# A change to a kernel

A Trainium2 kernel in Tile. Each change is traced through the code before it is run; then its result is given, and at the end why.

## The inputs

From the reference program:

~~~python
D_MODEL = 1024
BATCH = 1
SEQ = 256
DEPTH = 2
N_MEM = 256
N_MIXERS = 2
N_S5 = (DEPTH + 1) // 2
N_RET = DEPTH // 2
S5_GROUP = 16
S5_GROUPS = D_MODEL // S5_GROUP
S5_STATE = 64
DT_MIN = 1e-3
DT_MAX = 1e-1
RET_HEADS = 4
RET_QK_DIM = D_MODEL // RET_HEADS
RET_V_DIM = 2 * RET_QK_DIM
RET_VALUE_WIDTH = RET_HEADS * RET_V_DIM
RET_IN_WIDTH = 2 * D_MODEL + 2 * RET_VALUE_WIDTH
RET_CHUNK = 128
ROPE_BASE = 10000.0
XATTN_HEADS = 4
XATTN_DIM = D_MODEL // XATTN_HEADS
D_FF = 2816
MACARON_WEIGHT = 0.5
EPS = 1e-6
kernel_name = "hybrid_s5_retention_macaron_memxattn"
~~~

The reference program's inputs, by name, type and shape:

~~~text
x: float32 [1, 256, 1024]
mem: float32 [1, 256, 1024]
positions: int32 [1, 256]
norm_gains: float32 [2, 4, 1024]
mem_norm: float32 [1024]
final_norm: float32 [1024]
ffn1_w_in: float32 [2, 1024, 5632]
ffn1_w_out: float32 [2, 2816, 1024]
ffn2_w_in: float32 [2, 1024, 5632]
ffn2_w_out: float32 [2, 2816, 1024]
s5_lam_re: float32 [1, 64, 64]
s5_lam_im: float32 [1, 64, 64]
s5_log_dt: float32 [1, 64]
s5_b_re: float32 [1, 64, 64, 16]
s5_b_im: float32 [1, 64, 64, 16]
s5_c_re: float32 [1, 64, 16, 64]
s5_c_im: float32 [1, 64, 16, 64]
s5_d: float32 [1, 1024]
s5_w_glu: float32 [1, 1024, 2048]
ret_w_in: float32 [1, 1024, 6144]
ret_w_out: float32 [1, 2048, 1024]
xattn_w_q: float32 [2, 1024, 1024]
xattn_w_kv: float32 [2, 1024, 2048]
xattn_w_o: float32 [2, 1024, 1024]
~~~

## The kernel

This version passes the check below. Parts that the changes do not touch are left out, as marked.

~~~python
from contextlib import ExitStack
import numpy as np
import concourse.bass as bass
import concourse.tile as tile
from concourse import mybir
from concourse.masks import make_identity
from concourse._compat import with_exitstack
F32 = mybir.dt.float32
F32R = mybir.dt.float32r
BF16 = mybir.dt.bfloat16
I32 = mybir.dt.int32
AF = mybir.ActivationFunctionType
ALU = mybir.AluOpType
AX = mybir.AxisListType
P = 128
D = 1024
SEQ = 256
DFF = 2816
NB = DFF // 256
KFF = DFF // 128
# ... lines 21 to 30 left out
class Stream:
    def __init__(self, nc, raw_pool, w_pool, plan):
        self.nc, self.raw_pool, self.w_pool, self.plan = nc, raw_pool, w_pool, plan
        self.n_dma = self.n_split = self.n_get = 0
        self.raw, self.parts = {}, {}
        self.raw_open, self.w_open = [], []
        self.index = {c[0]: i for i, c in enumerate(plan)}
        self.t = 0.0
        self.eta, self.last_eta = {}, 0.0
        self.limit = None
        self.held = None
        self.cap = RAW_BUFS
        self.frozen = False
    def pump(self, splits=99, upto=-1):
        while True:
            moved = False
            if self.n_dma < len(self.plan) and len(self.raw_open) < self.cap and not self.frozen:
                key, src, dims, split = self.plan[self.n_dma]
                t = self.raw_pool.tile([P, 1024], F32, tag="raw", name="raw")
# ... lines 50 to 59 left out
                self.raw[self.n_dma] = t
                self.last_eta = max(self.last_eta, self.t) + 1.5
                self.eta[self.n_dma] = self.last_eta + 2.2
                self.raw_open.append(self.n_dma)
                self.n_dma += 1
                moved = True
            if self.n_split < self.n_dma:
# ... lines 67 to 70 left out
                elif len(self.w_open) < W_BUFS and splits > 0 and (i <= upto or self.t >= self.eta[i]) \
                        and (i <= upto or self.limit is None or i < self.index[self.limit]):
                    splits -= 1
                    hi = self.w_pool.tile([P, 1024], F32R, tag="wh", name="wh")
                    lo = self.w_pool.tile([P, 1024], F32R, tag="wl", name="wl")
                    raw = self.raw.pop(i)
                    self.nc.scalar.copy(hi, raw)
                    if self.held is None:
                        self.nc.vector.tensor_sub(lo, raw, hi.bitcast(F32))
                    else:
                        self.held.append((lo, raw, hi))
                    self.raw_open.remove(i)
                    self.parts[i] = (hi, lo)
                    self.w_open.append(i)
# ... lines 85 to 89 left out
        self.held = []
    def release(self, n=99):
        for lo, raw, hi in self.held[:n]:
            self.nc.vector.tensor_sub(lo, raw, hi.bitcast(F32))
        self.held = self.held[n:] if n < 99 else None
    def other(self, us):
        self.last_eta = max(self.last_eta, self.t) + us
    def get(self, key):
        i = self.index[key]
        if self.n_split <= i:
            self.pump(upto=i)
        assert i < (self.n_split if self.plan[i][3] else self.n_dma), (key, self.plan[self.n_split][0])
        return self.parts[i] if self.plan[i][3] else self.raw[i]
    def tick(self):
        self.pump(1)
    def done(self, key):
        i = self.index[key]
        if self.plan[i][3]:
            del self.parts[i]
            self.w_open.remove(i)
        else:
            del self.raw[i]
# ... lines 112 to 118 stand in the diff
    nc = tc.nc
    pe, act, dve, pool = nc.tensor, nc.scalar, nc.vector, nc.gpsimd
    cpool = ctx.enter_context(tc.tile_pool(name="cpool", bufs=1))
    big = ctx.enter_context(tc.tile_pool(name="big", bufs=1))
    raw_pool = ctx.enter_context(tc.tile_pool(name="rawp", bufs=RAW_BUFS))
    w_pool = ctx.enter_context(tc.tile_pool(name="wp", bufs=W_BUFS))
    sm = ctx.enter_context(tc.tile_pool(name="sm", bufs=2))
# ... lines 126 to 128 left out
    def acc(name="acc"):
        return ps_acc.tile([P, 512], F32, tag="acc", name=name)
# ... lines 131 to 137 left out
    def plan_in(key, w, width):
        v = w.rearrange("(k p) (s f) -> p k s f", p=P, s=2)
        for b in range(width // 256):
            for c in range(4):
                plan.append(((key, b, c), v[:, 2 * c:2 * c + 2, :, b * 256:(b + 1) * 256], (2, 2, 256), True))
    def plan_cols(key, w, c0, n, kk):
        v = w.rearrange("(k p) f -> p k f", p=P)
        for c in range(8 // kk):
            plan.append(((key, c), v[:, kk * c:kk * c + kk, c0:c0 + n], (kk, n), True))
    def plan_rows(key, w, order=None):
        for k in order or range(w.shape[0] // P):
            plan.append(((key, k), w[k * P:(k + 1) * P, :], (1024,), True))
# ... lines 150 to 153 left out
    def plan_kv(l, unit):
        w = I["xattn_w_kv"][l]
        if unit < 4:
            plan_cols(("kv", l, unit), w, unit * 256, 256, 4)
        else:
            plan_cols(("kv", l, unit), w, D + (unit - 4) * 512, 512, 2)
    def plan_tab(name, tab, q):
        plan.append(((name, q), tab[q], (1024,), False))
# ... lines 162 to 175 left out
    plan_in("glu", I["s5_w_glu"][0], D)
# ... lines 177 to 180 left out
    for h in range(4):
        plan_cols(("rv", h), rw, 2 * D + h * 512, 512, 2)
    for h in range(4):
        plan_cols(("rq", h), rw, h * 256, 256, 4)
        plan_cols(("rk", h), rw, D + h * 256, 256, 4)
    for h in range(4):
        plan_cols(("rg", h), rw, 4 * D + h * 512, 512, 2)
# ... lines 188 to 196 left out
    x = big.tile([P, 2, D], F32, tag="x", name="x")
    def mm(o, a, b, start, stop):
        ws.t += 0.216 if b.free_size() > 256 else 0.109
        pe.matmul(o, lhsT=a, rhs=b, start=start, stop=stop)
# ... lines 201 to 206 left out
    def run(o, pairs, first=True, last=True):
        n = len(pairs)
        for i, (a, b) in enumerate(pairs):
            mm(o, a, b, first and i == 0, last and i == n - 1)
    bg = []
    def bg_step():
        while bg:
            try:
                next(bg[0])
                return
            except StopIteration:
                bg.pop(0)
    def bg_flush():
        while bg:
            bg_step()
    rstd = {}
    def rsqrt(ms, n, name, more=None):
# ... lines 224 to 226 left out
        if more is None:
# ... lines 228 to 232 left out
    def mean_sq(src, ss):
        junk = sm.tile([P, D], BF16, tag="junk", name="junk", bufs=1)
        act.activation(junk[:, 0:src.shape[-1]], src, AF.Square, scale=1.0 / 32.0, accum_out=ss)
    def ssq(src, parts=1):
        ss = sm.tile([P, 2], F32, tag="ss", name="ss", bufs=4)
        for i in range(parts):
            n = D // parts
# ... lines 240 to 243 left out
    def transposes(src, g, xt, tt, halves=(0, 1)):
        split_all(xt, turned(src, g, tt, halves))
    def turned(src, g, tt, halves=(0, 1)):
        tmps = []
        for half in halves:
# ... lines 249 to 252 left out
            tmp = sm.tile([P, 4, P], F32, tag="t512", name="t512", bufs=2)
            gb = g[:, half * 4:half * 4 + 4].unsqueeze(2).to_broadcast([P, 4, P])
            dve.tensor_tensor(out=tmp, in0=pt, in1=gb, op=ALU.mult)
            tmps.append((tmp, (slice(None), slice(half * 4, half * 4 + 4), slice(tt * P, tt * P + P))))
        return tmps
    def split_all(xt, tmps):
# ... lines 259 to 266 stand in the diff
    class Norm:
        def __init__(self, n):
            self.n = n
            self.xt = None
            self.r = {}
            self.done = set()
        def stat(self, tt):
            self.r[tt] = ssq(x[:, tt, :], 1 + tt)
        def T(self, tt):
            if self.xt is None:
                self.xt = new_xt()
            if tt not in self.done:
                self.done.add(tt)
                transposes(x[:, tt, :], gain(self.n), self.xt, tt)
    def out_proj(keys, lhs, c, nxt, mids=None, tail=TAIL, tmids=None, rest=()):
        banks = [[acc() for _ in range(2)] for _ in range(2)]
        n = len(keys)
        def part(i, tt, halves=(0, 1)):
            wh, wl = ws.get(keys[i])
            a, b = lhs(i, tt)
            for h in halves:
                w = slice(h * 512, h * 512 + 512)
                o = banks[tt][h]
                mm(o, a, wh[:, w], i == 0, False)
                mm(o, a, wl[:, w], False, False)
                mm(o, b, wh[:, w], False, i == n - 1)
        def add(tt, h):
            o = x[:, tt, h * 512:(h + 1) * 512]
            dve.scalar_tensor_tensor(out=o, in0=banks[tt][h], scalar=c, in1=o, op0=ALU.mult, op1=ALU.add)
# ... lines 296 to 315 left out
        nxt.stat(0)
# ... lines 317 to 320 left out
        nxt.T(0)
# ... lines 322 to 329 left out
        nxt.stat(1)
    def glu_blocks(key, nblk, xt, evac, nrm=None, between=None, after=None, order=None, quiet=False, mid=None, banks=None):
        for b in range(nblk):
            for tt in range(2):
                bank = banks[tt] if banks and b == 0 else acc()
                if b == 0 and banks:
                    ws.tick()
                    ws.tick()
                elif b == 0:
                    kts = list(order or range(8))
                    wp = {kt: [w[:, kt % 2 * 512:kt % 2 * 512 + 512] for w in ws.get(key(b, kt // 2))] for kt in kts}
                    st = {kt: [t[:, kt, tt * P:tt * P + P] for t in (xt.hi, xt.lo)] for kt in kts}
                    run(bank, [(st[kt][0], wp[kt][0]) for kt in kts], True, False)
                    run(bank, [(st[kt][0], wp[kt][1]) for kt in kts], False, False)
                    late = [(st[kt][1], wp[kt][0]) for kt in kts]
                else:
                    for c in range(4):
                        wh, wl = ws.get(key(b, c))
                        for k in range(2):
                            kt = 2 * c + k
                            a, lo = (t[:, kt, tt * P:tt * P + P] for t in (xt.hi, xt.lo))
                            w = slice(k * 512, k * 512 + 512)
                            mm(bank, a, wh[:, w], kt == 0, False)
                            mm(bank, a, wl[:, w], False, False)
                            mm(bank, lo, wh[:, w], False, kt == 7)
                        if tt == 1:
                            ws.done(key(b, c))
# ... lines 357 to 362 left out
                if b == 0 and not banks:
                    if tt == 0 and nrm is not None:
                        nrm.T(1)
# ... lines 366 to 368 left out
                    if tt == 1:
                        for c in range(4):
                            ws.done(key(b, c))
# ... lines 372 to 374 left out
                evac(b, tt, bank)
                if after:
                    after(b, tt)
# ... lines 378 to 385 stand in the diff
            s = sm.tile([P, 256], F32, tag="s256", name="s256", bufs=2)
            act.activation(s, bank[:, 0:256], AF.Silu, scale=r)
            h = sm.tile([P, 256], F32, tag="h256", name="h256", bufs=4)
            dve.scalar_tensor_tensor(out=h, in0=bank[:, 256:512], scalar=r, in1=s, op0=ALU.mult, op1=ALU.mult)
            hs[b, tt] = h
        def hT_block(b):
# ... lines 392 to 395 left out
            split(hT.hi[:, 2 * b:2 * b + 2, :], hT.lo[:, 2 * b:2 * b + 2, :], pt)
# ... lines 397 to 400 left out
        glu_blocks(lambda b, c: (("in", l, w), b, c), NB, xt, evac, nrm, between, banks=banks)
# ... lines 402 to 405 left out
            pre_out()
        mids[4] = last_block
        out_proj([(("out", l, w), k) for k in range(KFF)],
# ... lines 409 to 423 stand in the diff
        yield
        pt = ptb()
        tr(pt[:, 0:8], gm, ident[0:8, 0:8])
        dve.tensor_copy(gain(8), pt[:, 0:8])
        out.append(new_mem())
        mem_t = out[0]
        rs = [ssq(raw[:, tt, :]) for tt in range(2)]
        yield
        for tt in range(2):
            act.activation(raw[:, tt, :], raw[:, tt, :], AF.Copy, scale=rs[tt])
        yield
        for tt in range(2):
# ... lines 436 to 460 stand in the diff
            for c in range(4):
                wh, wl = (w.rearrange("p (k f) -> p k f", k=2) for w in ws.get((("kv", l, u), c)))
                for k in range(2):
                    kt = 2 * c + k
                    for m in range(2):
                        t = slice(m * P, m * P + P)
                        mm(banks[m], mem_t.hi[:, kt, t], wh[:, k], kt == 0, False)
                        mm(banks[m], mem_t.hi[:, kt, t], wl[:, k], False, False)
                        mm(banks[m], mem_t.lo[:, kt, t], wh[:, k], False, kt == 7)
                    ws.tick()
                    if kt < 7:
                        yield
                ws.done((("kv", l, u), c))
            f = slice((u - 4) * 512, (u - 4) * 512 + 512)
            for m in range(2):
                split(v_view(kv.hi)[:, m, f], v_view(kv.lo)[:, m, f], banks[m])
        yield
    s5c = {}
    def s5_tables():
# ... lines 480 to 486 stand in the diff
        pool.dma_start(out=ldt, in_=I["s5_log_dt"][0].rearrange("(a b) -> a b", b=2))
        braw = big.tile([P, 2, 32, 16], F32, tag="Yh", name="braw")
        craw = big.tile([P, 2, 8, 2, 64], F32, tag="Yl", name="craw")
        dq = sm.tile([8, 4, 32], F32, tag="dq", name="dq", bufs=1)
        pool.dma_start(out=dq, in_=I["s5_d"][0].rearrange("(j q e) -> q j e", j=4, q=8))
        yield
        e32 = sm.tile([32, 2, 64], F32, tag="t512", name="e32", bufs=2)
        dve.tensor_copy(e32, ldt.unsqueeze(2).to_broadcast([32, 2, 64]))
        pt = ptb()
        tr(pt[:, 0:32], lam[:, 0], ident[0:32, 0:32])
        tr(pt[:, 32:64], lam[:, 1], ident[0:32, 0:32])
        tr(pt[:, 64:96], e32.rearrange("p a b -> p (a b)"), ident[0:32, 0:32])
        dve.tensor_copy(sc[:, 0:3].rearrange("p a b -> p (a b)"), pt[:, 0:96])
        yield
        act.activation(V["dt"], V["ldt"], AF.Exp)
        dve.tensor_mul(V["t0"], V["lr"], V["dt"])
        yield
        act.activation(V["mag"], V["t0"], AF.Exp)
        dve.tensor_mul(V["th"], V["li"], V["dt"])
        yield
# ... lines 507 to 518 left out
        yield
        load(1)
        yield
        load(2)
        yield from reduce_angle(V["th"], V["k"])
        yield
        act.activation(V["s"], V["th"], AF.Sin)
        act.activation(V["c"], V["th"], AF.Sin, scale=0.5)
        yield
        load(3)
        half_cos(V["c"])
        dve.tensor_mul(V["ar"], V["mag"], V["c"])
        dve.tensor_mul(V["ai"], V["mag"], V["s"])
        dve.tensor_scalar_sub(V["nr"], V["ar"], 1.0)
        dve.tensor_mul(V["t0"], V["lr"], V["lr"])
        dve.tensor_mul(V["t1"], V["li"], V["li"])
        dve.tensor_add(V["den"], V["t0"], V["t1"])
        dve.reciprocal(V["den"], V["den"])
        dve.tensor_mul(V["t0"], V["nr"], V["lr"])
        dve.tensor_mul(V["t1"], V["ai"], V["li"])
        dve.tensor_add(V["zr"], V["t0"], V["t1"])
        dve.tensor_mul(V["zr"], V["zr"], V["den"])
        yield
        load(4)
        yield
        load(5)
        dve.tensor_mul(V["t0"], V["ai"], V["lr"])
        dve.tensor_mul(V["t1"], V["nr"], V["li"])
        dve.tensor_sub(V["zi"], V["t0"], V["t1"])
        dve.tensor_mul(V["zi"], V["zi"], V["den"])
        yield
# ... lines 550 to 553 left out
        dve.tensor_copy(pw[:, 0, 1], V["ar"])
        dve.tensor_copy(pw[:, 1, 1], V["ai"])
# ... lines 556 to 559 left out
        for n in (1, 2, 4):
            t = [sm.tile([P, 4, 32], F32, tag="t512", name="tp", bufs=2)[:, 0:n] for _ in range(2)]
            a = [pw[:, c, n:n + 1].to_broadcast([P, n, 32]) for c in range(2)]
            for part in range(2):
                halves(dve, pw[:, :, n + 1:2 * n + 1], a, [pw[:, c, 1:n + 1] for c in range(2)], t, part)
            if n == 2:
                yield
        load(7)
        a8 = cpool.tile([P, 2, 8, 2, 4], F32, tag="a8", name="a8")
        p8 = [pw[:, c, 8].rearrange("p (j q) -> p q j", q=8) for c in range(2)]
        dve.tensor_copy(a8[:, 0, :, 0], p8[0])
        dve.tensor_copy(a8[:, 0, :, 1], p8[0])
        dve.tensor_scalar_mul(a8[:, 1, :, 0], p8[1], -1.0)
# ... lines 573 to 579 stand in the diff
        halves(dve, B, z, [braw[:, 0], braw[:, 1]], t, 0)
        yield
        halves(dve, B, z, [braw[:, 0], braw[:, 1]], t, 1)
        E16 = sm.tile([P, 16], F32, tag="E16", name="E16", bufs=1)
# ... lines 584 to 588 left out
        yield
        for c in range(2):
            act.copy(craw[:, c, :, 1], craw[:, c, :, 0])
        yield
        Cb = big.tile([P, 2, 32, 2, 16], F32, tag="W1", name="Cb")
        pool.memset(Cb.rearrange("p a b c d -> p (a b c d)"), 0.0)
        yield
        for c in range(2):
            for b in range(2):
                pt = acc("tp").rearrange("p (t r) -> p t r", t=4)
                for i in range(4):
                    tr(pt[:, i], craw[:, c, 4 * b + i].rearrange("p m s -> p (m s)"), ident)
                for g in range(2):
                    sl = slice(64 * g, 64 * g + 64)
                    src = pt[sl].rearrange("p t (r g h) -> p (t r) g h", g=2, h=16)[:, :, g]
                    d = CT[sl, c, 16 * b:16 * b + 16]
                    if c == 0:
                        act.copy(d, src)
                    else:
# ... lines 608 to 614 stand in the diff
        s5c["pad"] = pad = [sm.tile([P, 15, 16], F32, tag=f"pad{i}", name="pad", bufs=1) for i in range(2)]
        for i in range(2):
            pool.memset(pad[i], 0.0)
        pwq = pw.rearrange("p c n (j q) -> p c n j q", q=8)
        Bq = B.rearrange("p c (j q) h -> p c j q h", q=8)
        Cq = CT.rearrange("p c (j q) h -> p c j q h", q=8)
        full = [P, 4, 8, 16]
        def vrev(q, part):
            a = [pwq[:, c, 0:8, :, q][:, ::-1].rearrange("p n j -> p j n").unsqueeze(3).to_broadcast(full) for c in range(2)]
            b = [Bq[:, c, :, q].unsqueeze(2).to_broadcast(full) for c in range(2)]
            t = [sm.tile(full, F32, tag="t512", name="tv", bufs=2) for _ in range(2)]
            halves(dve, Vr2[:, q % 2], a, b, t, part)
        def ca(q, part):
            o = sY[:, 1].rearrange("p (c j t h) -> p c j t h", c=2, j=4, t=8)
            a = [pwq[:, c, 1:9, :, q].rearrange("p n j -> p j n").unsqueeze(3).to_broadcast(full) for c in range(2)]
            b = [Cq[:, c, :, q].unsqueeze(2).to_broadcast(full) for c in range(2)]
            t = [sm.tile(full, F32, tag="t512", name="tca", bufs=2) for _ in range(2)]
# ... lines 632 to 634 left out
        def vt(q, b):
            pt = acc("tp").rearrange("p (a e) -> p a e", a=4)
            for i in range(4):
                tr(pt[:, i], Vr2[:, q % 2, i % 2, 2 * b + i // 2].rearrange("p s h -> p (s h)"), ident)
            o = Yl[:, q] if q < 2 else sY[:, 0]
            act.copy(o[:, 512 * b:512 * b + 512], pt.rearrange("p a e -> p (a e)"))
            if b and q >= 2:
                pool.dma_start(out=tabV[q], in_=sY[:, 0])
        def kernels(q):
            Vr, pd = Vr2[:, q % 2], pads[q // 4][:, q % 4]
            pt = acc("tp")
# ... lines 646 to 649 left out
            act.copy(pd, pt[:, 0:P].rearrange("p (s h) -> p s h", h=16))
            dve.scalar_tensor_tensor(out=pd[:, 7], in0=E16, scalar=dT[:, q:q + 1], in1=pd[:, 7], op0=ALU.mult, op1=ALU.add)
        for part in range(2):
            vrev(0, part)
            yield
        for q in range(8):
# ... lines 656 to 658 left out
            yield
# ... lines 660 to 663 left out
            yield
            for part in range(2):
                ca(q, part)
                yield
    def reduce_angle(th, k):
        dve.tensor_scalar(k, th, 1.0 / TWO_PI, MAGIC, op0=ALU.mult, op1=ALU.add)
        dve.tensor_scalar_sub(k, k, MAGIC)
        yield
        for c in (C1, C2, C3):
            dve.scalar_tensor_tensor(out=th, in0=k, scalar=-c, in1=th, op0=ALU.mult, op1=ALU.add)
        yield
        dve.tensor_scalar(th, th, PI, -PI, op0=ALU.min, op1=ALU.max)
    def half_cos(c):
        dve.tensor_mul(c, c, c)
        dve.tensor_scalar(c, c, -2.0, 1.0, op0=ALU.mult, op1=ALU.add)
    class S5In:
# ... lines 680 to 686 stand in the diff
            for q in range(2, 4):
                nc.sync.dma_start(out=self.tabs[q], in_=tabV[q])
# ... lines 689 to 695 stand in the diff
                q = act if (tt, h) == (1, 0) else nc.sync
                q.dma_start(out=xn_d[tt][h].rearrange("j t f -> t j f"), in_=self.xn[:, tt, f].rearrange("t (j f) -> t j f", j=2))
            for h in range(2):
                p = 64 * tt + 32 * h
                nc.sync.dma_start(out=self.xc[p:p + 32], in_=xn_d[tt][h].rearrange("j (c s) f -> (j c) s f", s=8))
# ... lines 701 to 703 left out
        def T(self, tt):
            pass
    def s5(si, kv, fill, nxt):
# ... lines 707 to 712 left out
        def local_table(q):
            if not L2:
                L = big.tile([P, 2, 1024], F32, tag="Yh", name="L2")
                L2.extend([L[:, 0], L[:, 1]])
            pd, L = s5c["pad"][q % 2], L2[q % 2]
            pool.tensor_copy(pd[:, 0:8], s5c["pads"][q // 4][:, q % 4])
            lv = L.rearrange("p (g t h) -> p t g h", g=8, t=8)
            for b in range(2):
                pt = ptb().rearrange("p (t e) -> p t e", t=4)
                for i in range(4):
                    t = 4 * b + i
                    tr(pt[:, i], pd[:, 7 - t:15 - t].rearrange("p s h -> p (s h)"), ident)
                act.copy(lv[:, 4 * b:4 * b + 4], pt.rearrange("p t (g h) -> p t g h", h=16))
# ... lines 726 to 732 stand in the diff
        for b in range(4):
            pt = ptb().rearrange("p (g e) -> p g e", g=4)
            for i in range(4):
# ... lines 736 to 742 stand in the diff
                q = 2 * b + ql
                t = tv[q] if q < 4 else tab("tabV", q)
                vt = t.rearrange("p (j c g s) -> p j c g s", j=4, c=2, g=2)
                for g in range(2):
                    for j in range(4):
                        small(bank[32 * j:32 * j + 32, ql, :, g], U[:, 2 * q + g, 32 * j:32 * j + 32], vt[:, j, :, g], ql == 0 and g == 0, ql == 1 and g == 1, (0, 32 * j))
                if q >= 4:
# ... lines 750 to 756 stand in the diff
            for i in range(4):
                q, c = 2 * b + i // 2, i % 2
                tr(pt[:, P * i:P * i + P], vc[:, q, c].rearrange("p g s -> p (g s)"), ident)
            alt[b % 2](S[:, 1:32, 16 * b:16 * b + 16], pt.rearrange("p (e c) -> p c e", c=32)[:, 0:31])
        a8 = s5c["a8"]
        Sq = S.rearrange("p n (q c j) -> p n q c j", q=8, c=2)
        def scan():
            for n in range(2, 32):
# ... lines 765 to 770 left out
                yield
        sc = scan()
        late = [0.0]
        def adv(us):
            late[0] += us
            while late[0] > 0:
                late[0] -= 1.2
                next(sc, None)
        ws.limit = ("glu", 0, 0)
        ybank = {}
        for qh in range(2):
            for g in range(2):
                ybank[qh, g] = acc("y").rearrange("p (q e) -> p q e", q=4)
            for ql in range(4):
                q = 4 * qh + ql
# ... lines 786 to 794 left out
                for g in range(2):
                    for j in range(4):
                        small(ybank[qh, g][32 * j:32 * j + 32, ql], U[:, 2 * q + g, 32 * j:32 * j + 32],
                              lv[:, j, g], ql == 0, False, (0, 32 * j))
                if q == 1:
                    Y2 = big.tile([P, 2, 1024], F32, tag="Yl", name="ytab")
                    for i, t in enumerate([Y2[:, 0], Y2[:, 1]] + [t[:, 4096:5120].bitcast(F32) for t in (kv.hi, kv.lo)]):
                        nc.sync.dma_start(out=t, in_=tabC[i])
                        tC[i] = t
        Y2 = big.tile([P, 2, 1024], F32, tag="Yh", name="ytab")
# ... lines 805 to 807 left out
        tC[6] = [t[:, 5120:].bitcast(F32) for t in (kv.hi, kv.lo)]
        for c in range(2):
            nc.sync.dma_start(out=tC[6][c], in_=tabC[6][:, 512 * c:512 * c + 512])
        while fill(1.3, keep=3):
# ... lines 812 to 818 stand in the diff
            if not yT:
                yT.extend(big.tile([P, 8, SEQ], F32R, tag=t, name="yT") for t in ("Yh", "Yl"))
            for b in range(2):
                pt = acc("yt").rearrange("p (t e) -> p t e", t=4)
                for i in range(4):
                    tr(pt[:, i], yg[:, 4 * b + i, hf * P:hf * P + P], ident)
                src = pt.rearrange("p t (j c) -> p t j c", j=4)
                o = [t.rearrange("p (j a) (c t) -> p a t j c", a=2, t=8)[:, hf, 4 * b:4 * b + 4] for t in yT]
                split(o[0], o[1], src)
        def carry(q):
            qh, ql = q // 4, q % 4
# ... lines 830 to 833 left out
            for c in range(2):
                for j in range(4):
                    for g in range(2):
                        sl = slice(64 * g, 64 * g + 64)
                        small(ybank[qh, g][32 * j:32 * j + 32, ql], S[sl, :, (q * 2 + c) * 4 + j], ct[c][sl, j], False, ql == 3 and c == 1, (64 * g, 32 * j))
            if q == 7:
                ws.done(("tabC", q))
        def gelu(qh):
            for g in range(2):
                act.activation(ygv[:, g, 4 * qh:4 * qh + 4], ybank[qh, g].rearrange("p q (t h) -> p q t h", h=16),
# ... lines 844 to 861 left out
        yT = XT(*yT)
        def evac(b, tt, bank):
# ... lines 864 to 866 left out
            dve.tensor_tensor(out=h, in0=bank[:, 0:256], in1=s, op=ALU.mult)
            o = x[:, tt, b * 256:b * 256 + 256]
            dve.tensor_add(o, o, h)
            if b == 3:
                nxt.stat(tt)
        def between(b):
            if b == 3:
                nxt.T(0)
                return True
        glu_blocks(lambda b, c: ("glu", b, c), 4, yT, evac, None, between, order=[0, 2, 4, 6, 1, 3, 5, 7], quiet=True)
    def cross_attention(l, nrm, kv, filler, nxt):
        for i, _ in enumerate(filler):
# ... lines 879 to 888 stand in the diff
            def evac(b, tt, bank):
                act.copy(Qf[:, tt], bank)
            glu_blocks(lambda b, c: (("q", l, 0), c), 1, nrm.xt, evac, nrm, mid=lambda: turn_q(0))
            for tt in range(2):
                dve.tensor_scalar_mul(sc[:, tt:tt + 1], nrm.r[tt], 1.0 / 16.0)
        def turn_q(tt):
            pt = ptb().rearrange("p (k t) -> p k t", k=4)
            for k in range(4):
                tr(pt[:, k], Qf[:, tt, k * P:k * P + P], ident)
            for h in range(2):
# ... lines 899 to 918 stand in the diff
            mx = sm.tile([P, 2], F32, tag="xmx", name="xmx", bufs=2)
            nb = sm.tile([P, 2], F32, tag="xnb", name="xnb", bufs=2)
            su = sm.tile([P, 2], F32, tag="xsu", name="xsu", bufs=2)
            dve.tensor_reduce(mx, bank, axis=AX.X, op=ALU.max)
            dve.scalar_tensor_tensor(out=nb, in0=mx, scalar=-1.0, in1=sc, op0=ALU.mult, op1=ALU.mult)
            if mid:
                mid()
            p = sm.tile([P, 2, 256], F32, tag="t512", name="prob", bufs=2)
# ... lines 927 to 933 left out
        def turn(h):
            p = prob.pop(h)
            pt = ptb().rearrange("p (m t) -> p m t", m=2)
            for m in range(2):
                for tt in range(2):
                    tr(pt[:, m, tt * P:tt * P + P], p[:, tt, m * P:m * P + P], ident)
# ... lines 940 to 953 stand in the diff
        warm = sm.tile([P, 1], F32, tag="xw", name="xw", bufs=1)
        act.activation(warm, neghalf[:, 0:1], AF.Exp)
        scores(0)
        q_out(2, b2)
# ... lines 958 to 962 left out
        values(0)
        ws.tick()
        scores(3)
# ... lines 966 to 972 stand in the diff
        W = big.tile([P, 1792], F32, tag="W1", name="rope")
        dm = W[:, 0:1024].rearrange("p (h i) -> p h i", h=4)
        cs = W[:, 1024:1792].rearrange("p (c t) -> p c t", c=3)
        pi = sm.tile([P, SEQ], I32, tag="s256", name="pos", bufs=2)
# ... lines 977 to 980 left out
        rope["dm"], rope["cs"] = dm, cs
        yield
        dve.tensor_copy(cs[:, 2], pi)
        dve.tensor_scalar_mul(cs[:, 2], cs[:, 2], fr)
        k = sm.tile([P, SEQ], F32, tag="t512", name="kk", bufs=2)
        yield from reduce_angle(cs[:, 2], k)
        act.activation(cs[:, 0], cs[:, 2], AF.Sin, scale=0.5)
        act.activation(cs[:, 2], cs[:, 2], AF.Sin)
        yield
        half_cos(cs[:, 0])
        dve.tensor_scalar_mul(cs[:, 1], cs[:, 2], -1.0)
        yield
# ... lines 993 to 1003 stand in the diff
            dve.scalar_tensor_tensor(out=v[1][:, tt, b], in0=bank, scalar=nrm.r[tt], in1=v[0][:, tt, b].bitcast(F32),
                                     op0=ALU.mult, op1=ALU.subtract)
        wide = []
        def after_v(b, tt):
            if (b, tt) == (0, 1):
                for t in range(2):
                    wide.append(sm.tile([P, P], F32, tag="h256", name="rb", bufs=4))
                    dve.tensor_copy(wide[t], nrm.r[t].to_broadcast([P, P]))
        def between_v(b):
            if b == 1:
                pt = ptb().rearrange("p (a t) -> p a t", a=2)
                for t in range(2):
                    tr(pt[:, 0, t * P:t * P + P], wide[t], ident)
                dve.tensor_tensor(out=cs, in0=cs, in1=pt[:, 0].unsqueeze(1).to_broadcast([P, 3, SEQ]), op=ALU.mult)
                return True
# ... lines 1019 to 1042 stand in the diff
            split(pr[0][:, h % 2], pr[1][:, h % 2], s)
        def values(h):
            ph, pl = pr[0][:, h % 2], pr[1][:, h % 2]
            mv = sm.tile([P, 2, 2], F32, tag="bmv", name="bmv", bufs=2)
            banks = []
            for it in range(2):
                bank = acc("rv")
                pairs = []
                for j in range(it + 1):
                    c = slice(it * P, it * P + P) if j == 0 else slice(256, 384)
                    pairs += [(ph[:, c], v[0][:, j, h]), (ph[:, c], v[1][:, j, h]), (pl[:, c], v[0][:, j, h])]
# ... lines 1054 to 1057 left out
                banks.append(bank)
            r = rsqrt(mv[:, :, 1], 2, "grs")
            nb = sm.tile([P, 2], F32, tag="gnb", name="gnb", bufs=2)
            for it in range(2):
                pool.tensor_scalar(out=nb[:, it:it + 1], in0=mv[:, it, 0:1], scalar1=r[:, it:it + 1], scalar2=-1.0,
                                   op0=ALU.mult, op1=ALU.mult)
            def apply():
                for it in range(2):
                    act.activation(o[it][:, h], banks[it], AF.Identity, scale=r[:, it:it + 1], bias=nb[:, it:it + 1])
            return apply
        qk(0)
        qk(1)
        scores(0)
        qk(2)
# ... lines 1072 to 1074 left out
        qk(3)
# ... lines 1076 to 1078 left out
        yT = []
        def evac_g(b, tt, bank):
            s = sm.tile([P, 512], F32, tag="t512", name="sgate", bufs=2)
            act.activation(s, bank, AF.Silu, scale=nrm.r[tt])
# ... lines 1083 to 1089 stand in the diff
                    tr(pt[:, k], o[tt][:, h, k * P:k * P + P], ident)
                sl = (slice(None), slice(4 * h, 4 * h + 4), slice(tt * P, tt * P + P))
                split(yT[0][sl], yT[1][sl], pt)
        def between_g(b):
# ... lines 1094 to 1102 left out
        glu_blocks(lambda b, c: (("rg", b), c), 4, xt, evac_g, None, between_g, after_g)
        if pre_out:
            pre_out()
        out_proj([("ro", k) for k in range(16)],
                 lambda i, tt: (yT[0][:, i, tt * P:tt * P + P], yT[1][:, i, tt * P:tt * P + P]), 1.0, nxt,
                 {1: lambda: turn(3)})
    class Final:
        def __init__(self):
            self.gb = big.tile([P, D], F32, tag="W1", name="fb")
            pool.dma_start(out=self.gb, in_=I["final_norm"].partition_broadcast(P))
        def stat(self, tt):
            y = big.tile([P, D], F32, tag=("Yh", "Yl")[tt], name="fin")
            r = ssq(x[:, tt, :], 1 + tt)
            dve.tensor_mul(y, x[:, tt, :], self.gb)
            for h, q in enumerate((nc.sync, act)):
# ... lines 1118 to 1123 left out
        def T(self, tt):
            pass
    class Later:
        def __init__(self, make):
            self.make, self.obj = make, None
        def get(self):
            if self.obj is None:
# ... lines 1131 to 1136 left out
    with tc.manual_schedule():
        make_identity(nc, ident)
        warm = sm.tile([P, 512], BF16, tag="t512", name="warm", bufs=2)
# ... lines 1140 to 1155 left out
        next(tabs)
        wb = acc("warm")
        def spin(n):
            for i in range(n):
                mm(wb, warm[:, 0:P], warm, True, True)
# ... lines 1161 to 1165 left out
        n0.xt = new_xt()
        n0.done = {0, 1}
        banks = [acc() for _ in range(2)]
        stage = [0, 0]
        first = ("in", 0, 1)
        def part(tt, c, *kinds):
            for kind in kinds:
                a, b = {"hh": (0, 0), "lh": (1, 0), "hl": (0, 1)}[kind]
                w = ws.get((first, 0, c))[b]
                for k in range(2):
                    mm(banks[tt], (n0.xt.hi, n0.xt.lo)[a][:, 2 * c + k, tt * P:tt * P + P], w[:, k * 512:k * 512 + 512],
                       stage[tt] == 0, stage[tt] == 23)
                    stage[tt] += 1
        def high(tmp):
            for t, sl in tmp:
                act.copy(n0.xt.hi[sl], t)
        def low(tmp):
            for t, sl in tmp:
                dve.tensor_sub(n0.xt.lo[sl], t, n0.xt.hi[sl].bitcast(F32))
# ... lines 1185 to 1190 left out
        low(t0)
# ... lines 1192 to 1196 left out
        low(t1)
# ... lines 1198 to 1210 left out
        low(t0)
# ... lines 1212 to 1216 left out
        next(tabs)
        ws.get((first, 1, 1))
        next(tabs)
        n0.stat(0)
        ws.get((first, 1, 2))
        next(tabs)
# ... lines 1223 to 1227 left out
        bg.append(tabs)
        mem_t = []
        def mem_start():
            steps = mem_steps(mem_t)
            next(steps)
            bg.append(steps)
        si = Later(S5In)
        ffn(0, 1, n0, si, mem_start, banks)
        bg_flush()
        kv = new_kv()
# ... lines 1238 to 1262 left out
        kv = new_kv()
# ... lines 1264 to 1287 left out
    I = {n[3:]: nc.dram_tensor(n, a.shape, mybir.dt.from_np(a.dtype), kind="ExternalInput").ap() for n, a in arrays.items()}
# ... lines 1289 to 1293 left out
~~~

## The check

Each version is built for the chip and then run in the instruction-level simulator with its race detector on. The run must end, and the outputs must be finite and agree with the reference within bounds. A version can fail by a data race, a semaphore race, a deadlock, NaN or inf, wrong values, a read of memory that it has not written, or a refusal by the build. The simulator fills memory that was never written with NaN and refuses most reads of bytes that still belong to an earlier tile. Tile gives a tile its slot at its first write; tiles of one tag take their slots in the order in which the code first writes them, while other ready work may be reordered; a deadlock over slots is found when the kernel is built.

## Change 1, to the kernel above

~~~diff
--- before.py
+++ after.py
@@ -112,7 +112,10 @@
             self.raw_open.remove(i)
         self.pump(0)
 class XT:
-    def __init__(self, hi, lo):
+    def __init__(self, hi, lo=None):
+        self.both = None
+        if lo is None:
+            self.both, hi, lo = hi, hi[:, 0], hi[:, 1]
         self.hi, self.lo = hi, lo
 @with_exitstack
 def tile_trunk(ctx: ExitStack, tc: tile.TileContext, I: dict, out: bass.AP):
@@ -259,8 +262,7 @@
         for tmp, sl in tmps:
             split(xt.hi[sl], xt.lo[sl], tmp)
     def new_xt():
-        return XT(big.tile([P, 8, SEQ], F32R, tag="xTh", name="xTh"),
-                  big.tile([P, 8, SEQ], F32R, tag="xTl", name="xTl"))
+        return XT(big.tile([P, 2, 8, SEQ], F32R, tag="xT", name="xT"))
     def split(hi, lo, src, scale=None):
         act.copy(hi, src)
         dve.tensor_sub(lo, src, hi.bitcast(F32))
@@ -378,8 +380,7 @@
                 bg_step()
     def ffn(l, w, nrm, nxt, pre_out=None, banks=None):
         xt = nrm.xt
-        hT = XT(big.tile([P, KFF, SEQ], F32R, tag="A", name="hTh"),
-                big.tile([P, KFF, SEQ], F32R, tag="B", name="hTl"))
+        hT = XT(big.tile([P, 2, KFF, SEQ], F32R, tag="AB", name="hT"))
         hs = {}
         def evac(b, tt, bank):
             r = nrm.r[tt]
@@ -409,15 +410,18 @@
                  lambda i, tt: (hT.hi[:, i, tt * P:tt * P + P], hT.lo[:, i, tt * P:tt * P + P]),
                  0.5, nxt, mids)
     def new_kv():
-        return XT(big.tile([P, 5632], F32R, tag="A", name="kvh"), big.tile([P, 5632], F32R, tag="B", name="kvl"))
+        return XT(big.tile([P, 2, 5632], F32R, tag="AB", name="kv"))
     def k_view(t):
         return t[:, 0:2048].rearrange("p (k m) -> p k m", k=8)
+    def k_both(kv):
+        return kv.both[:, :, 0:2048].rearrange("p c (k m) -> p c k m", k=8)
     def v_view(t):
         return t[:, 2048:4096].rearrange("p (m f) -> p m f", m=2)
     def new_mem():
-        return XT(big.tile([P, 8, SEQ], F32R, tag="Mh", name="memh"), big.tile([P, 8, SEQ], F32R, tag="Ml", name="meml"))
+        return XT(big.tile([P, 2, 8, SEQ], F32R, tag="M", name="mem"))
     def mem_steps(out):
-        raw = big.tile([P, 2, D], F32, tag="xTl", name="mem_raw")
+        s5c["pair"] = pair = big.tile([P, 2, 2048], F32, tag="xT", name="s5pair")
+        raw = pair[:, 1].rearrange("p (t f) -> p t f", t=2)
         nc.sync.dma_start(out=raw, in_=I["mem"][0].rearrange("(t p) f -> p t f", p=P))
         gm = sm.tile([8, P], F32, tag="s256", name="gm", bufs=2)
         nc.sync.dma_start(out=gm, in_=I["mem_norm"].rearrange("(k p) -> k p", p=P))
@@ -436,25 +440,36 @@
             for half in range(2):
                 transposes(raw[:, tt, :], gain(8), mem_t, tt, (half,))
                 yield
-    def by_weights(key, xt, bank, ticks=True):
+    def by_weights(key, xt, ticks=True):
+        banks = [acc("bw").rearrange("p (c t) -> p c t", c=2) for _ in range(2)]
         for c in range(2):
             wh, wl = (w.rearrange("p (k f) -> p k f", k=4) for w in ws.get((key, c)))
             for k in range(4):
                 kt = 4 * c + k
                 for m in range(2):
                     f = slice(m * P, m * P + P)
-                    mm(bank[:, m], wh[:, k, f], xt.hi[:, kt], kt == 0 and m == 0, False)
-                    mm(bank[:, m], wh[:, k, f], xt.lo[:, kt], False, False)
-                    mm(bank[:, m], wl[:, k, f], xt.hi[:, kt], False, kt == 7 and m == 1)
+                    mm(banks[m], wh[:, k, f], xt.both[:, :, kt], kt == 0, False)
+                    mm(banks[m][:, 0], wl[:, k, f], xt.hi[:, kt], False, kt == 7)
                 if k % 2 and (ticks is True or c < ticks):
                     ws.tick()
                 if kt < 7:
                     yield
             ws.done((key, c))
+        low = sm.tile([P, 2, SEQ], F32, tag="t512", name="bws", bufs=2)
+        for m in range(2):
+            act.copy(low[:, m], banks[m][:, 1])
+        for m in range(2):
+            dve.tensor_add(low[:, m], low[:, m], banks[m][:, 0])
+        return low
+    def last(steps):
+        while True:
+            try:
+                next(steps)
+            except StopIteration as e:
+                return e.value
     def kv_unit(l, u, mem_t, kv):
         if u < 4:
-            bank = acc("kv").rearrange("p (m t) -> p m t", m=2)
-            yield from by_weights(("kv", l, u), mem_t, bank)
+            bank = yield from by_weights(("kv", l, u), mem_t)
             split(k_view(kv.hi)[:, 2 * u:2 * u + 2], k_view(kv.lo)[:, 2 * u:2 * u + 2], bank)
         else:
             banks = [acc("kv") for _ in range(2)]
@@ -480,7 +495,8 @@
         sc = sm.tile([P, 17, 32], F32, tag="sc", name="sc", bufs=1)
         names = "lr li ldt dt mag th k s c ar ai nr den zr zi t0 t1".split()
         V = {n: sc[:, i] for i, n in enumerate(names)}
-        lam = big.tile([32, 2, P], F32, tag="Mh", name="lam")
+        M = big.tile([P, 2, 2048], F32, tag="M", name="s5tab")
+        lam = M[0:32, 0, 0:256].rearrange("p (a b) -> p a b", a=2)
         ldt = sm.tile([32, 2], F32, tag="ldt", name="ldt", bufs=1)
         pool.dma_start(out=lam[:, 0], in_=I["s5_lam_re"][0].rearrange("(a b) p -> a (b p)", b=2))
         pool.dma_start(out=lam[:, 1], in_=I["s5_lam_im"][0].rearrange("(a b) p -> a (b p)", b=2))
@@ -573,7 +589,7 @@
         dve.tensor_copy(a8[:, 1, :, 1], p8[1])
         s5c["a8"] = a8
         yield
-        BC = big.tile([P, 2, 2, 32, 16], F32, tag="Ml", name="bc")
+        BC = M[:, 1].rearrange("p (a c r h) -> p a c r h", a=2, c=2, r=32)
         B, CT = BC[:, 0], BC[:, 1]
         t = [sm.tile([P, 32, 16], F32, tag="t512", name="tb", bufs=2) for _ in range(2)]
         z = [V[n].unsqueeze(2).to_broadcast([P, 32, 16]) for n in ("zr", "zi")]
@@ -608,7 +624,7 @@
                         act.mul(d, src, -1.0)
                     pool.tensor_copy(Cb[sl, c, 16 * b:16 * b + 16, g], d)
                 yield
-        Vr2 = big.tile([P, 2, 2, 4, 8, 16], F32, tag="Mh", name="Vr2")
+        Vr2 = M[:, 0].rearrange("p (a c j s h) -> p a c j s h", a=2, c=2, j=4, s=8)
         sY = big.tile([P, 2, 1024], F32, tag="Yh", name="sY")
         s5c["V"] = Yl = big.tile([P, 2, 1024], F32, tag="Yl", name="tabV01")
         s5c["pads"] = pads = [sm.tile([P, 4, 8, 16], F32, tag=t, name="pads", bufs=1) for t in ("sc", "pads")]
@@ -680,7 +696,7 @@
         def __init__(self):
             self.gb = big.tile([P, D], F32, tag="W1", name="gb")
             pool.dma_start(out=self.gb, in_=I["norm_gains"][0, 1].partition_broadcast(P))
-            self.xn = big.tile([P, 2, D], F32, tag="xTh", name="xn")
+            self.xn = s5c["pair"][:, 0].rearrange("p (t f) -> p t f", t=2)
             self.xc = None
             Y = big.tile([P, 2, 1024], F32, tag="Yh", name="ytab")
             self.tabs = {q: (Y if q // 2 else s5c["V"])[:, q % 2] for q in range(4)}
@@ -689,7 +705,7 @@
         def stat(self, tt):
             r = ssq(x[:, tt, :], 1 + tt)
             if self.xc is None:
-                self.xc = big.tile([P, 8, 256], F32, tag="xTl", name="xc")
+                self.xc = s5c["pair"][:, 1].rearrange("p (s f) -> p s f", s=8)
             for h in range(2):
                 f = slice(512 * h, 512 * h + 512)
                 dve.scalar_tensor_tensor(out=self.xn[:, tt, f], in0=x[:, tt, f], scalar=r, in1=self.gb[:, f], op0=ALU.mult, op1=ALU.mult)
@@ -726,7 +742,8 @@
         ws.limit = (("kv", 0, 2), 1)
         fill(11.8)
         alt = [act.copy, dve.tensor_copy]
-        xg = big.tile([P, 16, 8, 16], F32, tag="xTh", name="xg")
+        pair = s5c["pair"]
+        xg = pair[:, 0].rearrange("p (g s h) -> p g s h", g=16, s=8)
         for b in range(4):
             alt[b % 2](xg[:, 4 * b:4 * b + 4], si.xc[:, :, 64 * b:64 * b + 64].rearrange("p s (g h) -> p g s h", h=16))
         ws.limit = None
@@ -736,7 +753,7 @@
                 tr(pt[:, i], xg[:, 4 * b + i].rearrange("p s h -> p (s h)"), ident.rearrange("p (t j c) -> p j t c", t=2, j=4))
             alt[b % 2](U[:, 4 * b:4 * b + 4], pt)
         fill(1.0)
-        vc = big.tile([P, 8, 2, 2, 64], F32, tag="xTh", name="vc")
+        vc = pair[:, 0].rearrange("p (q c g s) -> p q c g s", q=8, c=2, g=2)
         for b in range(4):
             bank = acc("v").rearrange("p (q c g s) -> p q c g s", q=2, c=2, g=2)
             for ql in range(2):
@@ -750,7 +767,7 @@
                     ws.done(("tabV", q))
             alt[b % 2](vc[:, 2 * b:2 * b + 2].rearrange("p q c g s -> p (q c g s)"), bank.rearrange("p q c g s -> p (q c g s)"))
         fill(1.0)
-        S = big.tile([P, 32, 64], F32, tag="xTl", name="S")
+        S = pair[:, 1].rearrange("p (n e) -> p n e", n=32)
         dve.memset(S[:, 0], 0.0)
         for b in range(4):
             pt = ptb()
@@ -812,7 +829,7 @@
             adv(1.3)
         for _ in sc:
             pass
-        yg = big.tile([P, 8, 256], F32, tag="xTh", name="yg")
+        yg = pair[:, 0].rearrange("p (t e) -> p t e", t=8)
         ygv = yg.rearrange("p t (q g h) -> p g q t h", g=2, h=16)
         yT = []
         def y_out(hf):
@@ -879,10 +896,10 @@
             if i == 3:
                 nrm.T(1)
         Q = big.tile([P, 2, 2, 512], F32R, tag="W1", name="xq")
-        PT = big.tile([P, 2, 2, 512], F32R, tag="Mh", name="xp")
-        Qf = big.tile([P, 2, 512], F32, tag="Ml", name="xqf")
-        oT = XT(big.tile([P, 8, SEQ], F32R, tag="Yh", name="oTh"), big.tile([P, 8, SEQ], F32R, tag="Yl", name="oTl"))
-        K, V = [k_view(kv.hi), k_view(kv.lo)], [v_view(kv.hi), v_view(kv.lo)]
+        PT = big.tile([P, 2, 2, 512], F32R, tag="M", name="xp")
+        Qf = big.tile([P, 2, 512], F32, tag="Yh", name="xqf")
+        oTs = []
+        K, V = k_both(kv), [v_view(kv.hi), v_view(kv.lo)]
         sc = sm.tile([P, 2], F32, tag="xsc", name="xsc", bufs=1)
         prob = {}
         def first_q():
@@ -899,20 +916,21 @@
                 hi, lo = (Q[:, h, i].rearrange("p (m t) -> p m t", m=2)[:, :, tt * P:tt * P + P] for i in range(2))
                 split(hi, lo, pt[:, 2 * h:2 * h + 2])
         def q_of(h, mid=None):
-            bank = acc("q")
-            for i, _ in enumerate(by_weights(("q", l, h), nrm.xt, bank.rearrange("p (m t) -> p m t", m=2), 1 if h < 3 else 0)):
+            steps = by_weights(("q", l, h), nrm.xt, 1 if h < 3 else 0)
+            for i in range(7):
+                next(steps)
                 if i == 3 and mid:
                     mid()
-            return bank
+            return last(steps)
         def q_out(h, bank):
-            split(Q[:, h % 2, 0], Q[:, h % 2, 1], bank)
+            split(Q[:, h % 2, 0], Q[:, h % 2, 1], bank.rearrange("p m t -> p (m t)"))
         def scores(h, mid=None):
             bank = acc("s").rearrange("p (t m) -> p t m", t=2)
             qh, ql = (Q[:, h % 2, i].rearrange("p (m t) -> p m t", m=2) for i in range(2))
             for tt in range(2):
                 t = slice(tt * P, tt * P + P)
                 for m in range(2):
-                    kh, kl = K[0][:, 2 * h + m], K[1][:, 2 * h + m]
+                    kh, kl = (K[:, i, 2 * h + m] for i in range(2))
                     mm(bank[:, tt], qh[:, m, t], kh, tt == 0 and m == 0, False)
                     mm(bank[:, tt], qh[:, m, t], kl, False, False)
                     mm(bank[:, tt], ql[:, m, t], kh, False, tt == 1 and m == 1)
@@ -940,14 +958,17 @@
             pt = pt.rearrange("p m t -> p (m t)")
             split(PT[:, h % 2, 0], PT[:, h % 2, 1], pt)
         def values(h):
+            if not oTs:
+                oTs.append(XT(*(big.tile([P, 8, SEQ], F32R, tag=t, name="oT") for t in ("Yh", "Yl"))))
+            oT = oTs[0]
             bank = acc("o").rearrange("p (d t) -> p d t", d=2)
-            ph, pl = (PT[:, h % 2, i].rearrange("p (m t) -> p m t", m=2) for i in range(2))
+            pb = PT[:, h % 2].rearrange("p i (m t) -> p i m t", m=2)
             for d in range(2):
                 f = slice(h * 256 + d * P, h * 256 + d * P + P)
                 for m in range(2):
-                    mm(bank[:, d], V[0][:, m, f], ph[:, m], d == 0 and m == 0, False)
-                    mm(bank[:, d], V[0][:, m, f], pl[:, m], False, False)
-                    mm(bank[:, d], V[1][:, m, f], ph[:, m], False, d == 1 and m == 1)
+                    mm(bank[:, d], V[0][:, m, f], pb[:, 0, m], d == 0 and m == 0, False)
+                    mm(bank[:, d], V[0][:, m, f], pb[:, 1, m], False, False)
+                    mm(bank[:, d], V[1][:, m, f], pb[:, 0, m], False, d == 1 and m == 1)
             split(oT.hi[:, 2 * h:2 * h + 2], oT.lo[:, 2 * h:2 * h + 2], bank)
         first_q()
         b2 = q_of(2, lambda: turn_q(1))
@@ -966,7 +987,7 @@
         values(1)
         ws.tick()
         out_proj([(("wo", l), k) for k in range(8)],
-                 lambda i, tt: (oT.hi[:, i, tt * P:tt * P + P], oT.lo[:, i, tt * P:tt * P + P]), 1.0, nxt,
+                 lambda i, tt: tuple(t[:, i, tt * P:tt * P + P] for t in (oTs[0].hi, oTs[0].lo)), 1.0, nxt,
                  {0: lambda: turn(2), 1: lambda: turn(3), 2: lambda: values(2)}, 5, {3: lambda: values(3)}, ((1, 1), (2, 1)))
     rope = {}
     def rope_steps():
@@ -993,11 +1014,11 @@
     def retention(nrm, nxt, pre_out=None):
         dm, cs = rope["dm"], rope["cs"]
         xt = nrm.xt
-        Ah = big.tile([P, 5632], F32R, tag="A", name="vh")
-        Al = big.tile([P, 5632], F32R, tag="B", name="vl")
+        AB = big.tile([P, 2, 5632], F32R, tag="AB", name="rv")
+        Ah, Al = AB[:, 0], AB[:, 1]
         v = [t[:, 0:4096].rearrange("p (j h f) -> p j h f", j=2, h=4) for t in (Ah, Al)]
         pr = [t[:, 4096:4864].rearrange("p (b i) -> p b i", b=2) for t in (Ah, Al)]
-        QK = [big.tile([P, 2, 2, 512], F32R, tag=t, name="rqk") for t in ("Mh", "Ml")]
+        QK = big.tile([P, 2, 2, 2, 512], F32R, tag="M", name="rqk")
         o = [big.tile([P, 4, 512], F32, tag=t, name="ro") for t in ("Yh", "Yl")]
         def evac_v(b, tt, bank):
             act.activation(v[0][:, tt, b], bank, AF.Copy, scale=nrm.r[tt])
@@ -1019,24 +1040,22 @@
         glu_blocks(lambda b, c: (("rv", b), c), 4, xt, evac_v, nrm, between_v, after_v)
         def qk(h):
             for i, n in enumerate(("rq", "rk")):
-                bank = acc("qk").rearrange("p (m t) -> p m t", m=2)
-                for _ in by_weights((n, h), xt, bank):
-                    pass
+                bank = last(by_weights((n, h), xt))
                 a, b = [sm.tile([P, 2, SEQ], F32, tag="t512", name="rot", bufs=2) for _ in range(2)]
                 dve.tensor_tensor(out=a, in0=bank, in1=cs[:, 0].unsqueeze(1).to_broadcast([P, 2, SEQ]), op=ALU.mult)
                 dve.tensor_tensor(out=b, in0=bank[:, ::-1], in1=cs[:, 1:3], op=ALU.mult)
                 dve.tensor_add(a, a, b)
-                d = [t[:, h % 2, i].rearrange("p (m t) -> p m t", m=2) for t in QK]
+                d = [QK[:, i, h % 2, c].rearrange("p (m t) -> p m t", m=2) for c in range(2)]
                 split(d[0], d[1], a)
         def scores(h):
             bank = acc("rs").rearrange("p (j i) -> p j i", j=2)
-            qh, ql, kh, kl = (QK[x_][:, h % 2, i].rearrange("p (m t) -> p m t", m=2) for i in range(2) for x_ in range(2))
+            q, k = (QK[:, i, h % 2].rearrange("p c (m t) -> p c m t", m=2) for i in range(2))
             for j in range(2):
                 t = slice(j * P, j * P + P)
                 for m in range(2):
-                    mm(bank[:, j], kh[:, m, t], qh[:, m], j == 0 and m == 0, False)
-                    mm(bank[:, j], kh[:, m, t], ql[:, m], False, False)
-                    mm(bank[:, j], kl[:, m, t], qh[:, m], False, j == 1 and m == 1)
+                    mm(bank[:, j], k[:, 0, m, t], q[:, 0, m], j == 0 and m == 0, False)
+                    mm(bank[:, j], k[:, 0, m, t], q[:, 1, m], False, False)
+                    mm(bank[:, j], k[:, 1, m, t], q[:, 0, m], False, j == 1 and m == 1)
             s = sm.tile([P, 384], F32, tag="t512", name="rp", bufs=2)
             dve.tensor_mul(s[:, 0:256], bank[:, 0], dm[:, h])
             dve.tensor_mul(s[:, 256:384], bank[:, 1, P:], dm[:, h, 0:P])
@@ -1083,7 +1102,8 @@
             dve.tensor_mul(o[tt][:, b], o[tt][:, b], s)
         def turn(h):
             if not yT:
-                yT.extend(big.tile([P, 16, SEQ], F32R, tag=t, name="ryT") for t in "AB")
+                t = big.tile([P, 2, 16, SEQ], F32R, tag="AB", name="ryT")
+                yT.extend((t[:, 0], t[:, 1]))
             for tt in range(2):
                 pt = ptb().rearrange("p (k t) -> p k t", k=4)
                 for k in range(4):
~~~

### Trace

1. The diff, hunk by hunk.
 - `XT` may take one tile and keep it as `both`, with hi and lo as halves.
 - `new_xt`: tags xTh and xTl become one xT tile. In `ffn`, A and B become AB. `new_kv` and `new_mem` likewise become AB and M. `k_both` is new.
 - `mem_steps`: `mem_raw` becomes half 1 of a new `pair` tile on xT, kept in `s5c`.
 - `by_weights`: takes two "bw" PSUM banks itself, issues one 512-column matmul and one 256-column matmul per (k, m), and returns an SBUF tile `low` (tag t512). `last` is new; `kv_unit` uses the returned tile.
 - `s5_tables`: `lam`, `BC` and `Vr2` become views of an M tile.
 - `S5In` and `s5`: `xn`, `xc`, `xg`, `vc`, `S` and `yg` become views of `pair`.
 - `cross_attention`: PT on M, `Qf` on Yh, `oT` made late, `q_of` and `q_out` adapted, `values` re-sliced.
 - `retention`: AB and M tiles, `qk` takes the returned tile, `QK` re-indexed, `ryT` is one tile.

2. Sizes of the merged tiles. xT is 2·8·256·4 = 16384 bytes per partition, the same as two 8192-byte tiles. The AB tile for hT is 2·22·256·4 = 45056, and for kv 2·5632·4 = 45056, the same as A plus B. `ryT` is 2·16·256·4 = 32768 and fits in AB. M is 16384. `QK` is 2·2·2·512·4 = 16384. No growth.

3. Matmul shapes in `by_weights`. `xt.both[:, :, kt]` is [P, 2, 256], 512 columns, and `banks[m]` is [P, 2, 256] fp32 = 2048 bytes, exactly one bank. `kt == 0` starts the bank, and the start flag clears the whole bank's bits, as the Trainium skill's PSUM page states. The next matmul, into `banks[m][:, 0]`, has start False and so accumulates onto columns that the first has just written. At kt=3 both accumulate; at kt=7 the second carries stop. Column half 0 ends as wh·hi + wl·hi and half 1 as wh·lo. Does half 1 need a stop? That page reports that `last_mm` has no observable effect on hardware, so there the sum is complete.

4. The combine: `act.copy(low[:, m], banks[m][:, 1])`, then `dve.tensor_add(low[:, m], low[:, m], banks[m][:, 0])`. The VectorE add has one PSUM input and one SBUF input, which is legal; the tile's semaphores come from the framework. The value equals the old three-term sum.

5. Control flow. `by_weights` yields after kt = 0..6, seven times. `q_of` calls `next` seven times, with `mid` at i=3, then `last(steps)` runs kt=7 and receives `low` through StopIteration. `yield from` in `kv_unit` receives the same value, and `split` follows with no yield between. Correct counts.

6. S5 views. `pair[:, 0]` serves `xn`, `xg`, `vc`, `yg` in turn; `pair[:, 1]` serves `raw`, `xc`, `S`. These are now accesses to one tile, so the ordinary read/write dependencies order them rather than slot release. Is `s5c["pair"]` set before `S5In` reads it? `mem_start` performs `next(steps)`, and it is handed to `ffn` as `pre_out`, called before `out_proj`, where `nxt.stat(0)` uses `si`. The body of `Later.get` is partly left out, but that order supplies the key. `lam` takes `M[0:32, 0, 0:256]`, written by two DMAs before the transposes read it.

7. `Qf` on Yh and `oT` on Yh. `oT` is created inside the first `values`, after `turn_q(0)` and `turn_q(1)` have been issued, so Yh passes from `Qf` to `oT` in written order. `K[:, i, 2 * h + m]` selects hi or lo and then the key tile; the shape is [P, 256]. Sound.

8. Tag t512 in `cross_attention`. It has two slots. `b2` now sits in one from `q_of(2, ...)` until `q_out(2, b2)`. `scores(0)` puts `prob` in the other, then `q_out` reads `b2` and frees its slot. The next few lines, where `q_of(3)` would meet the live `prob` tiles, are left out; nothing is concluded there.

9. Tag t512 in `retention`'s `qk`, where every line is printed. Does the returned tile add a third live user? Take the first trip, h=0, n="rq".
 - `bank = last(by_weights((n, h), xt))`: `bank` is `low`, made by `sm.tile([P, 2, SEQ], F32, tag="t512", name="bws", bufs=2)`. Its first write is `act.copy(low[:, 0], ...)`; call its slot s0.
 - `a, b = [sm.tile(..., tag="t512", name="rot", bufs=2) ...]`: same pool `sm`, same tag, two slots in all.
 - `dve.tensor_tensor(out=a, in0=bank, ...)` first writes `a`: it takes s1 once any older tile there is released.
 - `dve.tensor_tensor(out=b, in0=bank[:, ::-1], ...)` first writes `b` and needs a slot. s0 holds `low`, which this very instruction reads, so `low` is released only after it. s1 holds `a`, which `dve.tensor_add(a, a, b)` and `split(d[0], d[1], a)` still read, and both follow the write of `b`.

10. Can reordering open it? Every release that could give `b` a slot depends on `b` being written: `low` through its second read, `a` through the add that consumes `b`. If `b` were written before `a`, the written order of one tag would be broken; even so the roles only swap, since `a` also reads `low`. Three tiles must be live together over two slots. Before the change `bank` was a PSUM tile from `acc("qk")`, so only `a` and `b` used t512. The cycle recurs on all eight passes (h = 0..3, two names); the first already blocks.

11. Remaining retention edits. `QK[:, i, h % 2, c]` is written for i=0 (q), i=1 (k) with c=0 hi, c=1 lo; `scores` reads `k[:, 0, m, t]` and `q[:, 1, m]` consistently. `yT.extend((t[:, 0], t[:, 1]))` replaces A and B. No other fault.

12. Weighing. The arithmetic and the merged tiles hold up. The three live t512 tiles in `qk` form a wait cycle on every schedule, ahead of any numerical result; the forecast is a slot deadlock found when the kernel is built.

Verdict before the run: it deadlocks (chance of passing: 3 in 100).

### Result

The version deadlocked.

~~~text
DeadlockException: Deadlock detected!
Tile raw_7663 (needed by I-7664, InstDMACopy from kernel.py::59) is waiting for a slot of tag 'raw' (without tag= or offset=, a tile's tag is its name) of pool 'rawp' (bufs=5); all of that tag's slots are held by raw_7557, raw_7569, raw_7581, raw_7605, raw_7627.
Tile rot_7643 (needed by I-7645, InstTensorTensor from kernel.py::1046) is waiting for a slot of tag 't512' of pool 'sm' (bufs=2); all of that tag's slots are held by bws_7637, rot_7642.
If the tiles on a line above must be live at the same time, raise bufs= for their tag or give some of them another tag.
  line 1310, in kernel: with tile.TileContext(nc) as tc:
~~~

## Trying a fix

Steps 9 and 10 found this cycle: `rot_7643`, line 1046's output, needs a 't512' slot while `bws_7637` and `rot_7642` hold both. One repair leaves `qk` two live t512 tiles; rotating inside `low` does so without new space.

~~~diff
--- before.py
+++ after.py
@@ -1042,8 +1042,8 @@
             for i, n in enumerate(("rq", "rk")):
                 bank = last(by_weights((n, h), xt))
-                a, b = [sm.tile([P, 2, SEQ], F32, tag="t512", name="rot", bufs=2) for _ in range(2)]
-                dve.tensor_tensor(out=a, in0=bank, in1=cs[:, 0].unsqueeze(1).to_broadcast([P, 2, SEQ]), op=ALU.mult)
-                dve.tensor_tensor(out=b, in0=bank[:, ::-1], in1=cs[:, 1:3], op=ALU.mult)
-                dve.tensor_add(a, a, b)
+                a = sm.tile([P, 2, SEQ], F32, tag="t512", name="rot", bufs=2)
+                dve.tensor_tensor(out=a, in0=bank[:, ::-1], in1=cs[:, 1:3], op=ALU.mult)
+                dve.tensor_tensor(out=bank, in0=bank, in1=cs[:, 0].unsqueeze(1).to_broadcast([P, 2, SEQ]), op=ALU.mult)
+                dve.tensor_add(a, a, bank)
                 d = [QK[:, i, h % 2, c].rearrange("p (m t) -> p m t", m=2) for c in range(2)]
                 split(d[0], d[1], a)
~~~

Each pass of `qk` now writes `low` and one `rot` tile, which fit the two slots. The reversed read precedes the in-place product, so both products use the unrotated values, and that product reads and writes the same elements. SBUF does not grow. The remaining risk is a second slot wait, for t512 or for the two PSUM banks of `by_weights`, in left-out lines of `retention` or the second cross attention; it looks small. Chance of passing: 86 in 100.

The patched version passed the check.

The run confirms that `qk` builds and that the patched rotation agrees with the reference; the patched version was not run on a chip. The patch cures the fault for the check. It keeps the whole change and gives up one independence: the in-place product must follow the reversed read, both already on VectorE. A tag of its own for `bws` would also break this cycle, at 2048 bytes per partition for each buffer; it was not run, and whether SBUF has that room is not shown.

## Why change 1 failed

The deciding rule is that a tag has as many slots as its `bufs`, and a slot is freed only after the last access to its tile; the message's own "all of that tag's slots are held by" shows it. Before the change the result came in a PSUM bank from `acc("qk")`, so t512 held just `a` and `b`. The line on the raw tag is likely a consequence: its slots wait for splits and matmuls queued behind the blocked instruction.

On a chip. The build stops while the instructions are being ordered, so no program exists and nothing reaches a chip.

The trace in hindsight. The forecast before the first run was right. Steps 9 and 10 decided it, and both hold.

Recounted: 2·8·256·4 = 16384, 2·22·256·4 = 45056 and 2·16·256·4 = 32768 bytes; seven yields for kt 0 to 6; eight passes of `qk`. Step 6 leaned on left-out lines of `Later.get` and on those just above the call `pre_out()`, which is itself printed. Step 8 left the meeting of `b2`, the later `q_of` result and `prob` open. The patched version leaves those lines alone, so its pass settles that meeting for the check. The same pass agrees with steps 2 to 7 and 11, though no run tested those hunks one by one. The equality in step 4 is to be read up to fp32 rounding, since the terms are now summed in another order.

To carry over. When a change adds a tile to a rotating tag, as when a helper's result moves from PSUM into SBUF, look at the first write of each tile of that tag. Count the new tile and the older ones that this write or later code still accesses, and compare with `bufs`.
